# A change to a kernel

A Trainium2 kernel in Tile. Each change is traced through the code before it is run; then its result is given, and at the end why.

## The reference

~~~python
import numpy as np
def setup_inputs():
    m, k, n = 4096, 4096, 4096
    return {
        "a": np.random.randn(m, k).astype(np.float32),
        "b": np.random.randn(k, n).astype(np.float32),
        "alpha": np.float32(0.01),
    }
def reference(a: np.ndarray, b: np.ndarray, alpha: np.float32) -> np.ndarray:
    x = np.matmul(a, b)
    return np.where(x > 0, x, alpha * x)
import numpy as _np_drawn
_drawn = setup_inputs
def setup_inputs():
    _np_drawn.random.seed(242238721)
    return _drawn()
~~~

## The kernel

This version passes the check below. Parts that the changes do not touch are left out, as marked.

~~~python
from contextlib import ExitStack
import concourse.bass as bass
import concourse.tile as tile
from concourse import mybir
from concourse._compat import with_exitstack
from concourse.masks import make_identity
P = 128
DT = mybir.dt.float16
BF16 = mybir.dt.bfloat16
FP32 = mybir.dt.float32
U32 = mybir.dt.uint32
SQUARE = mybir.ActivationFunctionType.Square
I32 = mybir.dt.int32
ADD = mybir.AluOpType.add
SUB = mybir.AluOpType.subtract
# ... lines 16 to 22 left out
KC = 8
KW = KC * P
KU = 4
RUNS = [2, 1]
NT = 512
MT = 4
RM = MT * P
TURNS = [[0], [0, 1], [1, 2, 3], [2, 3]]
# ... lines 31 to 36 stand in the diff
@with_exitstack
def kernel_body(
    ctx: ExitStack,
    tc: tile.TileContext,
    a: bass.AP,
    b: bass.AP,
    alpha,
    out: bass.AP,
):
    nc = tc.nc
    M, K = a.shape
# ... lines 48 to 50 left out
    G = M // (2 * RM)
    J = N // (2 * NT)
    small_pool = ctx.enter_context(tc.tile_pool(name="small", bufs=1))
    a_pool = ctx.enter_context(tc.tile_pool(name="ablk", bufs=2))
    x_pool = ctx.enter_context(tc.tile_pool(name="x", bufs=3))
    b_pool = ctx.enter_context(tc.tile_pool(name="bblk", bufs=2))
    a16_pool = ctx.enter_context(tc.tile_pool(name="a16", bufs=3))
    c_pool = ctx.enter_context(tc.tile_pool(name="c", bufs=2))
    dram_pool = ctx.enter_context(tc.tile_pool(name="kept", bufs=1, space=bass.MemoryType.DRAM))
# ... lines 60 to 72 left out
    half = per * P // 2
# ... lines 74 to 79 left out
    for _ in range(11):
        nc.tensor.matmul(wp, w[:, :P], w, start=True, stop=True)
    at = {}
    bt = {}
    def new_a(g, h, u):
        if (g, h, u) not in at:
            tag = f"a{h + 1}{u // 2 + 1}"
            at[g, h, u] = a_pool.tile([P, KC // 2, RM, 2], DT, name=tag, tag=tag)
        return at[g, h, u]
    def new_b(j, u, nt):
        if (j, u, nt) not in bt:
            tag = f"b{u // 2 + 1}{nt + 1}"
            bt[j, u, nt] = b_pool.tile([P, KC, NT], DT, name=tag, tag=tag)
        return bt[j, u, nt]
    def load_a(row, k0, kw, tiles, to, dt=DT):
# ... lines 95 to 115 left out
    def pieces_a(g, h, u, urgent=False):
# ... lines 117 to 126 left out
        pieces = [piece(mt, tiles, r) for mt in range(0, MT, tiles) for r in range(RUNS[u])]
# ... lines 128 to 144 left out
    def b_rows(j, u, c, wide, nt=None, whole=False):
# ... lines 146 to 155 left out
    def a_cols(t, c, mt, is_plain=False):
        rows = slice(mt * P, (mt + 1) * P)
        return plain(t)[:, c, rows] if is_plain else t[:, c // 2, rows, c % 2]
    def new_bank(i):
        return psum_pool.tile([P, NT], FP32, name="ps", tag=f"ps{i}")
# ... lines 161 to 164 left out
    class Measure:
        def __init__(self, which, parts, pairs, room=None):
            self.which, self.parts, self.pairs, self.room = which, parts, pairs, room
            self.held = []
        def place(self, n):
            if self.room is not None:
                return self.room[n] if isinstance(self.room, list) else self.room[:, n]
            return a16_pool.tile([P, 2048], BF16, name="sq", tag="a16")
        def square(self, n):
            to = self.place(n)
            nc.scalar.activation(to, self.parts[n], SQUARE)
            self.held.append(to)
        def begin(self):
            for n in range(3):
                self.square(n)
        def end(self):
            total, *more = self.held
            nc.vector.tensor_add(total, total, more[0])
            self.square(3)
            nc.vector.tensor_add(total, total, more[1])
            nc.vector.tensor_add(total, total, self.held[3])
            fold(self.which, total, self.place(2), self.pairs)
    def fold(which, total, turned, pairs, weight=1.0):
# ... lines 188 to 204 left out
    class MeasureFirst(Measure):
        def end(self):
            for pairs, n in ((False, 0), (True, 2)):
                if n:
                    self.square(3)
                total = self.held[n]
                nc.vector.tensor_add(total, total, self.held[n + 1])
                fold(self.which, total, self.held[n + 1], pairs, 2.0)
    def halves(t):
        t = t.rearrange("p x y -> p (x y)") if len(t.shape) == 3 else t.rearrange("p c m e -> p (c m e)")
        return [t[:, :2048], t[:, 2048:]]
# ... lines 216 to 229 left out
    for i, (_, h, u, _, _) in enumerate(steps):
        made = pieces_a(0, h, u, i == 1) if i else []
        more = []
        if u not in seen:
            more = [lambda u=u, c=c, nt=nt: load_b(0, u, c, 2, nt)
# ... lines 235 to 241 left out
    part = {}
# ... lines 243 to 245 left out
    def spill(t, h, mt, banks):
        for nt in range(2):
            kept = part[h][:, mt, nt * NT:(nt + 1) * NT]
# ... lines 249 to 255 left out
    def leave_first(h, mt):
        kept = part[h][:, mt, :]
# ... lines 258 to 283 left out
    def turn_a(i, r, tiles):
        k = slice(r * rw, (r + 1) * rw)
        shared = r and tiles == 1
# ... lines 287 to 301 left out
        to = plain(a0)[:, r * per:(r + 1) * per, first * P:(i + tiles) * P]
        turned = turned.rearrange("p c t m -> p c (t m)")
        copy = nc.vector.tensor_copy if r else nc.scalar.copy
        copy(to, turned)
    def round_b(i):
        for nt, copy in ((0, nc.scalar.copy), (1, nc.vector.tensor_copy)):
# ... lines 308 to 310 left out
    late = []
    banks = {}
    open_bank = {"late": False}
    def mm0(mt, c, nt, stop=False):
# ... lines 315 to 324 left out
        for nt in range(2):
# ... lines 326 to 328 left out
        return next(m for m in range(len(order) - n) if order[n + 1 + m][0] == "b")
# ... lines 330 to 352 left out
    room = x_pool.tile([P, 4, KC // 2 * RM], BF16, name="room", tag="x")
    part[0] = x_pool.tile([P, MT, 2 * NT], FP32, name="part", tag="x")
    for fetch in fetches[1]:
        fetch()
    for nt in range(2):
        for mt, c in waiting:
            mm0(mt, c, nt, stop=c == KC - 1)
    turns[1][0](0, 1)
    for mt in range(MT):
# ... lines 362 to 368 left out
    c_rooms = [c_pool.tile([P, 2048], BF16, name="sq", tag=f"c{n % 2}") for n in range(4)]
    first_columns = [
        Measure(1, halves(bt[0, 0, nt]) + halves(bt[0, 1, nt]), False, places)
        for nt, places in enumerate((room, c_rooms))]
    for i in range(1, len(steps)):
        t, h, u, first, last = steps[i]
        head = 0 if not new[i] else KC // 2 if last else KC
# ... lines 376 to 379 left out
            head = KC // RUNS[u]
            groups = [([(mt, c) for mt in range(MT) for c in range(head)], None)]
        groups += [([(mt, c) for c in range(head, KC)], mt if last else None) for mt in range(MT)]
        following = turns[i + 1] if i + 1 < len(steps) else []
        where = [0, 3] if len(following) < 4 else range(4)
        if i > 1 and i + 1 < len(steps):
# ... lines 386 to 391 stand in the diff
        t, h, u, first, last = steps[i]
        if first:
            banks = {(mt, nt): new_bank(2 * mt + nt) for mt in range(MT) for nt in range(2)}
            if h not in part:
                part[h] = x_pool.tile([P, MT, 2 * NT], FP32, name="part", tag="x")
        for g, (todo, leaves) in enumerate(groups):
            for mt, c in todo:
                for nt in range(2):
                    mm(banks[mt, nt], h, u, mt, nt, c, first and c == 0, last and c == KC - 1)
            if i == 5 and g > 1:
                spill(t, h, leaves, banks)
            for piece, turn in enumerate(following):
                if where[piece] == g:
                    turn()
            if leaves is not None and (i != 5 or g == 1):
                spill(t, h, leaves, banks)
            if leaves is not None and t and i != 5:
                leave_first(h, leaves)
        if i == 3:
            for m in first_columns:
                m.begin()
# ... lines 413 to 428 stand in the diff
    def fetch_b(i, quads, ks):
        if i >= len(regions):
            return
# ... lines 432 to 439 stand in the diff
        half = u // 2
        t = b_pool.tile([P, KC, NT], DT, name="b", tag=f"b{half + 1}{nt + 1}")
# ... lines 442 to 449 stand in the diff
            nc.sync.dma_start(t.rearrange("p c n -> p (c n)"), kept_half[j][u - 2, nt])
        else:
            for c in range(0, KC, 4):
                nc.gpsimd.dma_start(t[:, c:c + 4, :], b_rows(j, u, c, 4, nt, g > 0))
            if j == CACHED:
                wide = KC // (RUNS + [1, 1])[u]
                for c in range(0, KC, wide):
                    nc.sync.dma_start(rows_of(kept[nt], u, c, wide, False), t[:, c:c + wide, :])
    have_b = {(0, u, nt): bt[1, u, nt] for u in range(2) for nt in range(2)}
    s = {}
    whole_s = {}
    first_a = at[0, 0, 0]
# ... lines 462 to 473 left out
    def new_s(g, name):
        t = whole_s[g, name] = x_pool.tile([P, 2, KC // 2, RM, 2], DT, name=name, tag="x")
        for k in range(2):
            s[g, name, k] = t[:, k]
        return t
# ... lines 479 to 492 left out
    def operand(g, name, k):
        if name[0] == "s":
            return s[g, name, k]
        return at[g, int(name[1]) - 1, 2 * (int(name[2]) - 1) + k]
# ... lines 497 to 518 left out
    def judge(line):
        ends = small_pool.tile([P, 3, 2], FP32, name="ends")
# ... lines 521 to 527 left out
        most, least, total, ok, more = (
            small_pool.tile([1, 2], FP32, name=name) for name in ("most", "least", "total", "ok", "more"))
        for t, n, op in ((most, 0, MAX), (least, 1, MIN), (total, 2, ADD)):
            nc.vector.tensor_reduce(t, by[:, n], axis=X, op=op)
        nc.vector.tensor_scalar(more, least, EVEN, None, op0=MULT)
        nc.vector.tensor_tensor(ok, most, more, LE)
        for t, limit, op in ((most, GREATEST, LE), (least, LEAST, GE), (total, 1e30, LE)):
            nc.vector.tensor_scalar(more, t, limit, None, op0=op)
            nc.vector.tensor_tensor(ok, ok, more, MULT)
        good = small_pool.tile([1, 1], I32, name="good")
        nc.vector.tensor_tensor(good, ok[:, :1], ok[:, 1:], MULT)
        yield good
# ... lines 540 to 546 stand in the diff
        (3, 0): (B22, [], None, None), (3, 3): (B22, [], None, None),
    }
    PRODUCTS = [("a11", 0, 0), ("a12", 1, 0), ("s2", 0, 0), ("s3", 0, 1), ("s1", 0, 0), ("a22", 1, 0), ("s4", 1, 1)]
# ... lines 550 to 557 stand in the diff
    def a_quarter(t):
        return t.rearrange("p (c m e) -> p c m e", m=HALF, e=2)
    def b_quarter(t):
        return t.rearrange("p (c n) -> p c n", n=HALF)
    def quarters_of_b(i, half, nt):
        return {(k, n): have_b[i, 2 * half + k, nt][:, :, n * HALF:(n + 1) * HALF]
                for k in range(2) for n in range(2)}
    def quarters_of_a(g, name):
        return {(h, k): operand(g, name, k)[:, :, h * HALF:(h + 1) * HALF, :] for h in range(2) for k in range(2)}
    def t3_of_b(y):
        nc.vector.tensor_tensor(y[0, 1], y[1, 1], y[0, 1], SUB)
    def sums_of_b(y, to, some=(2, 4, 1)):
        tt = nc.vector.tensor_tensor
        f = lambda n: b_quarter(to[n])
        if 2 in some:
            tt(f(2), y[0, 1], y[0, 0], ADD)
        if 4 in some:
            tt(f(4), y[1, 0], f(2), SUB)
        if 1 in some:
            tt(f(1), y[1, 1], f(2), SUB)
    def sums_of_a(g, name, room, some=(1, 2, 3, 4), made=None):
        x = {key: q.rearrange("p c m e -> p c (m e)") for key, q in quarters_of_a(g, name).items()}
        made = {} if made is None else made
        def make(n, x0, x1, op):
            if n not in some:
                return
            made[n] = room(n)
            f = lambda t: made[t].rearrange("p (c m) -> p c m", m=2 * HALF) if isinstance(t, int) else x[t]
            nc.vector.tensor_tensor(f(n), f(x0), f(x1), op)
            nc.sync.dma_start(kept_q[name][n - 1], made[n])
        make(1, (1, 0), (1, 1), ADD)
        make(2, 1, (0, 0), SUB)
        make(3, (0, 0), (1, 0), SUB)
        make(4, (0, 1), 2, SUB)
# ... lines 592 to 602 left out
    def sums_of_s3(g, some, room=None):
        x = {key: by_chunk(q) for key, q in quarters_of_a(g, "s3").items()}
        rooms = s3_rooms(g)
        sx = {n: by_chunk(room) for n, room in rooms.items()}
# ... lines 607 to 616 left out
    def load_sums(name, to, which, queue=nc.sync):
        for n in which:
            queue.dma_start(to[n], kept_q[name][n - 1])
    def quarter_product(xq, yq, to, first=False, by_row=False, banks=1):
        order = [(c, m) for c in range(KC) for m in range(2)]
        if by_row:
            order = [(c, m) for m in range(2) for c in range(KC)]
        for c, m in order:
            rows = slice(m * P, (m + 1) * P)
            nc.tensor.matmul(
                to[m], xq[:, c // 2, rows, c % 2], yq[:, c, :],
                start=first and c == 0 and m < banks, stop=c == KC - 1, skip_group_check=True,
            )
    def into(bank):
        return [bank[:, m * HALF:(m + 1) * HALF] for m in range(2)]
    def pair(bank):
        return bank.rearrange("p (m n) -> p m n", m=2)
    def new_a16(_=None):
        return a16_pool.tile([P, QUARTER], DT, name="q16", tag="a16")
    def load_s2(g, k, later=False):
        t = s[g, "s2", k]
        if later:
            nc.vector.memset(t[:, 0, :1, :1], 0.0)
        nc.sync.dma_start(t.rearrange("p c m e -> p (c m e)"), kept_s2[k])
    def keep_s2(g):
        for k in range(2):
            nc.sync.dma_start(kept_s2[k], s[g, "s2", k].rearrange("p c m e -> p (c m e)"))
    def next_a(g, h, half):
# ... lines 645 to 670 stand in the diff
            for mt, k, c in order:
                t = operand(g, name, k)
                nc.tensor.matmul(
                    banks[mt], a_cols(t, c, mt, t is first_a), B(half, nt, k)[:, c, :],
                    start=first and (k, c) == todo[0], stop=(k, c) == todo[-1], skip_group_check=not first,
                )
# ... lines 677 to 687 stand in the diff
            x = quarters_of_a(g, "s3")
            one, other, third, fourth = banks
            t = lambda n: b_quarter(tq[n])
            block = lambda r, n: pairs[r][:, :, n * HALF:(n + 1) * HALF]
            quarter_product(x[0, 1], b[1, 0], into(fourth), True)
            quarter_product(x[0, 0], b[0, 0], into(one), True)
            nc.scalar.copy(block(0, 0), pair(one))
            quarter_product(x[1, 1], t(4), into(third), True)
            nc.scalar.copy(block(1, 0), pair(third))
            quarter_product(sx[2], t(2), into(one))
            nc.scalar.copy(block(0, 1), pair(one))
# ... lines 699 to 704 left out
        def fourth_by_seeds(banks, tq, sx, sq, late, pairs):
            b = quarters_of_b(i, 0, 1)
            x = quarters_of_a(g, "s3")
            chain, shared, one, other = banks
# ... lines 709 to 721 left out
            nc.scalar.copy(one, chain)
            nc.scalar.copy(block(1, 1), pair(chain))
            quarter_product(sx[4], b[1, 1], into(other))
            nc.scalar.copy(block(0, 1), pair(other))
            sq[4] = sq["room"] = late
            load_sums("a22", sq, (4,))
            quarter_product(x[1, 1], t(4), into(one))
            nc.scalar.copy(block(1, 0), pair(one))
            return [(block(r, 1), pair(shared)) for r in (1, 0)]
        def fifth_in_quarters(y, banks, tq, sx, pairs, between):
            b = quarters_of_b(i, 0, 0)
# ... lines 733 to 754 stand in the diff
            quarter_product(a_quarter(sx[1]), t(1), into(shared), True)
            room = copied(1, 0, shared)
            next(between)
            for r in (0, 1):
# ... lines 759 to 764 stand in the diff
        def sixth_in_quarters(pairs, banks, v_pairs, v, y, tq, sq):
            b = quarters_of_b(i, 1, 0)
            x = quarters_of_a(g, "a22")
            chain, shared, one, other = banks
            t = lambda n: b_quarter(tq[n])
            sx = lambda n: a_quarter(sq[n])
            next_t, next_s = {}, {}
            y7 = quarters_of_b(i, 1, 1)
            def more(r, n, t):
                block = pairs[r][:, :, n * HALF:(n + 1) * HALF]
                nc.vector.tensor_add(block, pair(t), block)
            def following(n, room=None):
                next_s[n] = new_a16() if room is None else room
# ... lines 778 to 784 stand in the diff
            leave(v_pairs, 1, 1)
            quarter_product(sx(2), t(2), into(chain))
            nc.scalar.copy(other, chain)
            following(2)
            sums_of_b(y7, next_t, (2,))
            quarter_product(x[0, 1], b[1, 0], into(one))
            more(0, 0, one)
            for r in (0, 1):
                more(r, 1, shared)
            next_t[4] = tq[2]
            if not final:
                sums_of_b(y7, next_t, (4,))
            quarter_product(sx(3), b[0, 1], into(chain))
            nc.scalar.copy(one, chain)
            more(1, 1, chain)
            following(1, sq.get("last"))
            quarter_product(sx(4), b[1, 1], into(other))
            more(0, 1, other)
            following(3, sq.get("room"))
            quarter_product(x[1, 1], t(4), into(one))
            more(1, 0, one)
# ... lines 806 to 835 stand in the diff
            x = quarters_of_a(g, "s4")
            t = lambda n: b_quarter(tq[n])
# ... lines 838 to 844 stand in the diff
            quarter_product(x[0, 0], b[0, 0], ones, True, banks=2)
# ... lines 846 to 855 stand in the diff
                nc.scalar.copy(part(kept[m], 1), ones[m])
# ... lines 857 to 865 stand in the diff
            for m in range(2):
# ... lines 867 to 875 stand in the diff
            for to, bank in zip(acc, banks):
                nc.vector.tensor_add(to, bank, to)
        def add_v():
            for to, more in zip(u2_pairs, v_pairs):
                f = lambda t: t.rearrange("p m n -> p (m n)")
                nc.vector.tensor_add(f(to), f(to), f(more))
        def leave(pairs, h, nt, some=(0, 1)):
            for r, t in enumerate(pairs):
# ... lines 884 to 900 left out
        def fetch_a(h, half, n):
            if n == 0:
                coming["rows", h, half] = small_pool.tile([P, 16], FP32, name="rows", tag=f"rows{half}")
            coming[h, half][n][0]()
        def square_a(h, half, n):
            square_rows(coming[h, half][n][1].held[0], n, coming["rows", h, half])
            if n == MT - 1:
                rows_made.append(coming["rows", h, half])
        def turn_a_in(h, half, n):
            coming[h, half][n][1]()
            square_a(h, half, n)
        def bring_a(h, half, some=range(MT)):
            if turning:
# ... lines 914 to 950 stand in the diff
            if have_t2:
                break
            b_sum(B(0, 1, k), B(1, 1, k), B(0, 1, k), SUB)
# ... lines 954 to 965 stand in the diff
            next(judged)
# ... lines 967 to 976 stand in the diff
            b_sum(B(1, 0, ks[0]), B(1, 0, ks[0]), B(0, 0, ks[0]), SUB)
            t3_of_b(quarters_of_b(i, 0, 1))
            bring_a(0, 0, [1, 2])
        u1_pairs, _ = keep(z, side)
        leave(u1_pairs, 0, 0)
        if g:
            bring_a(0, 0, [3])
        if in_fourth:
            for k in ks:
                b_sum(B(1, 0, k), B(1, 0, k), B(0, 0, k), SUB)
        if final:
# ... lines 988 to 990 left out
        if i == 0:
            sum_a(g, "s4")
        for k in [] if in_fourth else ks[1:] if turning and g else ks:
            b_sum(B(1, 0, k), B(1, 0, k), B(0, 0, k), SUB)
        if turning and g:
            for n in range(3):
                fetch_a(0, 1, n)
        if first_of_group and g:
            keep_x21(g, "s4")
# ... lines 1000 to 1006 stand in the diff
        if late_ones:
            late_ones[0].begin()
# ... lines 1009 to 1015 stand in the diff
            tq, sx4 = {2: t[:, 0], 4: t[:, 1], 1: t[:, 2]}, t[:, 3]
            sums_of_b(quarters_of_b(i, 0, 1), tq, (2, 4, 1))
# ... lines 1018 to 1024 stand in the diff
                if len(halves_of) == 1:
                    b_sum(to, x1, to, SUB)
                else:
                    nc.vector.tensor_tensor(to, x1, to, SUB)
# ... lines 1029 to 1037 stand in the diff
            sq = {4: t[:, 3]}
# ... lines 1039 to 1045 stand in the diff
            else:
# ... lines 1047 to 1086 stand in the diff
            parts = fourth_by_seeds(z, tq, {**s3_rooms(g), 4: a_quarter(late)}, sq, late, v_pairs)
            for to, bank in parts:
                nc.vector.tensor_add(to, bank, to)
            add_v()
            tq = t6
            sums_of_b(y6, tq, (4,))
        elif turning and g:
            v_pairs, v, parts = fourth_in_quarters(z, tq, {**s3_rooms(g), 4: a_quarter(sx4)})
            if turning:
                for n in range(3):
                    turn_a_in(0, 1, n)
            for n, (to, bank) in enumerate(parts):
                nc.vector.tensor_add(to, bank, to)
# ... lines 1100 to 1106 stand in the diff
            product(3, z, True)
            v_pairs, v = keep(z, side)
        if in_quarters and first_of_group:
            tq = {2: t[:, 0], 1: t[:, 1], 4: t[:, 2]}
        fetch_b(i + 1, [(0, 1)], (1, 0) if in_fourth else (0, 1) if turning and g else ks)
        if turning:
            new_s(g + 1, "s2")
# ... lines 1114 to 1121 left out
            load_x21(g, "s4")
        for m in late_ones[1:]:
            m.begin()
            m.end()
        if in_quarters and first_of_group:
            t3_of_b(quarters_of_b(i, 1, 0))
            sums_of_b(quarters_of_b(i, 1, 0), tq)
            t3_of_b(quarters_of_b(i, 1, 1))
            add_v()
        if not in_fourth:
            product(4, y, False)
# ... lines 1133 to 1139 stand in the diff
            leave(v_pairs, 1, 1)
        if turning:
            for n in range(1, MT):
                turn_a_in(1, 0, n)
            note_rows(1)
        if fifth:
            fifth = measure(i + 1, *fifth)
            fifth.begin()
            fifth.end()
        if not in_fourth:
            fetch_b(i + 1, [(0, 0)], ks)
# ... lines 1151 to 1164 left out
        if sixth:
            sixth = measure(i + sixth[0], *sixth)
            sixth.begin()
            sixth.end()
        if turning:
            note_rows()
            fetch_a(1, 1, 3)
            coming[1, 1][3][1]()
            for name in ("s1", "s2"):
                sum_a(g + 1, name)
# ... lines 1175 to 1188 stand in the diff
            fetch_b(i + 1, [(1, 1)], ks)
            kept_c, _ = keep(y, side)
            if turning:
                square_a(1, 1, 3)
            leave(kept_c, 0, 1)
        side = 1 - side
    back = dram_pool.tile([MT, P, NT], FP32, name="back")
    about_to_leave = 2 * regions[-1][0], 2 * regions[-1][1] + 1
    with tc.If(even == 0):
        for m in range(M // RM):
# ... lines 1199 to 1207 left out
            for n in range(N // NT):
                banks = [new_bank(n % 2 * 4 + mt) for mt in range(MT)]
# ... lines 1210 to 1229 left out
    for to, t in last:
# ... lines 1231 to 1259 left out
~~~

## The check

Each version is built for the chip and then run in the instruction-level simulator with its race detector on. The run must end, and the outputs must be finite and agree with the reference within bounds. A version can fail by a data race, a semaphore race, a deadlock, NaN or inf, wrong values, a read of memory that it has not written, or a refusal by the build. The simulator fills memory that was never written with NaN and refuses most reads of bytes that still belong to an earlier tile. Tile gives a tile its slot at its first write; tiles of one tag take their slots in the order in which the code first writes them, while other ready work may be reordered; a deadlock over slots is found when the kernel is built.

## Change 1, to the kernel above

~~~diff
--- before.py
+++ after.py
@@ -31,6 +31,7 @@
 CACHED = 2
 LAST = 1
 OTHERS = (0, 3)
+KEPT_T = {CACHED: 1, 0: 2, 3: 2}
 EVEN = 4.0
 GREATEST = 1e7
 LEAST = 1.0
@@ -386,6 +387,7 @@
             for fetch in fetches[i + 1]:
                 fetch()
         if i == 5:
+            first_measure.end()
             for u, nt in ((u, nt) for u in range(2) for nt in range(2)):
                 for c in range(0, KC, 4):
                     load_b(1, u, c, 4, nt)
@@ -413,16 +415,19 @@
         if i == 4:
             for m in first_columns:
                 m.end()
+            first_measure = Measure(0, halves(at[0, 1, 0]) + halves(at[0, 1, 1]), True, room)
+            first_measure.begin()
         if i == 5:
             for mt in range(MT):
                 leave_first(h, mt)
         if i == 5:
-            first_measure = Measure(0, halves(at[0, 1, 0]) + halves(at[0, 1, 1]), True, room)
-            first_measure.begin()
+            last_columns = Measure(1, halves(bt[0, 2, 0]) + halves(bt[0, 3, 0]), False, c_rooms)
+            last_columns.begin()
         if i == 6:
-            first_measure.end()
+            last_columns.end()
     kept = dram_pool.tile([2, KU * KW, NT], DT, name="kept")
-    kept_t = {name: dram_pool.tile([2, P, KC * NT], DT, name=f"kept_{name}") for name in ("t3", "t2")}
+    kept_t = {(name, j): dram_pool.tile([2, P, KC * NT], DT, name=f"kept_{name}_{j}")
+              for name in ("t3", "t2") for j in KEPT_T}
     kept_half = {j: dram_pool.tile([2, 2, P, KC * NT], DT, name=f"kept_half{j}") for j in (LAST, *OTHERS)}
     regions = [(0, j) for j in range(1, J)]
     regions += [(g, j) for g in range(1, G) for j in ([2, 0, 3, 1] if g < G - 1 else [2, 0, 1, 3])]
@@ -432,8 +437,8 @@
         for half, nt in quads:
             for k in ks:
                 fetch_unit(i, 2 * half + k, nt)
-    def move_t(name, t, k, out, queue=nc.sync):
-        ends = kept_t[name][k], t.rearrange("p c n -> p (c n)")
+    def move_t(name, j, t, k, out, queue=nc.sync):
+        ends = kept_t[name, j][k], t.rearrange("p c n -> p (c n)")
         queue.dma_start(*(ends if out else ends[::-1]))
     def fetch_unit(i, u, nt, later=False):
         g, j = regions[i]
@@ -442,8 +447,8 @@
         have_b[i, u, nt] = t
         if later:
             nc.vector.memset(t[:, :1, :1], 0.0)
-        if g > 1 and j == CACHED and (half, nt) == (0, 1):
-            move_t("t3", t, u, False)
+        if g > KEPT_T.get(j, G) and (half, nt) == (0, 1):
+            move_t("t3", j, t, u, False)
         elif g and j == CACHED:
             nc.sync.dma_start(t, rows_of(kept[nt], u, 0, KC, True))
         elif half and (g and j == LAST or g > 1 and j in OTHERS):
@@ -540,7 +545,7 @@
     A11, A12, A22 = (0, 0, 0), (0, 0, 1), (0, 1, 1)
     B11, B12, B21, B22 = ((1, half, nt) for half in range(2) for nt in range(2))
     EARLY = {
-        (1, 3): [B11], (2, 0): [B21], (2, 3): [B21], (2, 1): [B12], (3, 1): [B11, B21],
+        (1, 3): [B11], (1, 1): [B11], (2, 3): [B21], (2, 1): [B12], (3, 1): [B21],
     }
     MEASURED = {
         (0, 1): (None, [A11, B22], B12, B11), (0, 2): (B21, [B22, A22], B12, A12),
@@ -550,8 +555,8 @@
     HALF = NT // 2
     QUARTER = KC * HALF
     kept_s2 = dram_pool.tile([2, P, KC * RM], DT, name="kept_s2")
-    kept_q = {name: dram_pool.tile([4, P, QUARTER], DT, name=f"kept_q{name}") for name in ("a22", "s4", "s1")}
-    FIFTH = {(1, 0), (1, 3), (2, 0), (2, 3), (3, 0), (3, 1), (3, 3)}
+    kept_q = {name: dram_pool.tile([4, P, QUARTER], DT, name=f"kept_q{name}") for name in ("a22", "s4", "s1", "a11")}
+    FIRST = {(2, 3), (3, 1), (3, 3)}
     kept_s3 = dram_pool.tile([P, QUARTER], DT, name="kept_s3")
     kept_x21 = {name: dram_pool.tile([P, QUARTER], DT, name=f"kept_x{name}") for name in ("a22", "s4")}
     side = 0
@@ -645,26 +650,42 @@
         made = [p for k in range(2) for p in pieces_a(g, h, 2 * half + k)]
         return made
     in_quarters = False
+    Y, Z = [4, 5, 6, 7], [0, 1, 2, 3]
     for i, (g, j) in enumerate(regions):
         ks = (1, 0) if in_quarters else (0, 1)
         late_s2 = in_quarters
         final = i == len(regions) - 1
         turning = i + 1 < len(regions) and regions[i + 1][0] != g
         B = lambda half, nt, k: have_b[i, 2 * half + k, nt]
-        ybank = 0 if i % 2 == 0 else 4
-        zbank = 4 - ybank
+        in_first = (g, j) in FIRST
+        if in_first:
+            shared_bank = Z[1]
+            Y, Z = [Z[2], Z[3], Y[0], Z[0]], [Y[1], Y[2], Z[1], Y[3]]
+        else:
+            Y, Z = Z, Y
         def keep_half():
             for nt in range(2):
                 for k in ks:
                     nc.sync.dma_start(kept_half[j][k, nt], B(1, nt, k).rearrange("p c n -> p (c n)"))
         def product(n, banks, first):
             name, half, nt = PRODUCTS[n]
+            if in_first:
+                for k in ks:
+                    for q in (0, 1, 3, 2):
+                        for c in range(KC):
+                            for m, to in enumerate(into(banks[q])):
+                                nc.tensor.matmul(
+                                    to, a_cols(operand(g, name, k), c, q // 2 * 2 + m),
+                                    B(half, nt, k)[:, c, q % 2 * HALF:(q % 2 + 1) * HALF],
+                                    start=False, stop=(k, c) == (ks[-1], KC - 1), skip_group_check=True,
+                                )
+                return
             ks_here = (0, 1) if n == 0 and second_of_group else ks
             todo = [(k, c) for k in ks_here for c in range(KC)]
             order = [(mt, k, c) for k, c in todo for mt in range(MT)]
-            if n == 0 or n == 2 and in_fourth:
+            if n == 0:
                 order[-16:] = [(mt, k, c) for mt in range(MT) for k, c in todo[-4:]]
-            elif n == 1 or n == 4 and in_fourth:
+            elif n == 1:
                 order[:16] = [(mt, k, c) for mt in range(MT) for k, c in todo[:4]]
             if n == 0 and late_s2:
                 order = [(mt, k, c) for k in ks_here for mts in ((0, 1), (2, 3)) for c in range(KC) for mt in mts]
@@ -677,11 +698,22 @@
         def new_c(side):
             pairs = [c_pool.tile([P, 2, NT], FP32, name="c", tag=f"c{side}") for _ in range(2)]
             return pairs, [pairs[mt // 2][:, mt % 2, :] for mt in range(MT)]
+        def onto(y, r, n):
+            if in_first:
+                return into(y[2 * r + n])
+            return [y[2 * r + m][:, n * HALF:(n + 1) * HALF] for m in range(2)]
+        def pieces(pairs, banks):
+            if in_first:
+                return [(pairs[q // 2][:, :, q % 2 * HALF:(q % 2 + 1) * HALF], pair(banks[q])) for q in range(4)]
+            return [(pairs[mt // 2][:, mt % 2, :], banks[mt]) for mt in range(MT)]
         def keep(banks, side):
             pairs, kept = new_c(side)
-            for mt in range(MT):
-                nc.scalar.copy(kept[mt], banks[mt])
+            for to, bank in pieces(pairs, banks):
+                nc.scalar.copy(to, bank)
             return pairs, kept
+        def add_pieces(pairs, banks):
+            for to, bank in pieces(pairs, banks):
+                nc.vector.tensor_add(to, bank, to)
         def fourth_in_quarters(banks, tq, sx):
             pairs, kept = new_c(side)
             b = quarters_of_b(i, 0, 1)
@@ -733,22 +765,25 @@
             x = quarters_of_a(g, "s1")
             chain, shared = banks[:2]
             t = lambda n: b_quarter(tq[n])
-            onto = lambda r, n: [y[2 * r + m][:, n * HALF:(n + 1) * HALF] for m in range(2)]
+            onto_y = lambda r, n: onto(y, r, n)
             def copied(r, n, bank):
                 room = pairs[r][:, :, n * HALF:(n + 1) * HALF]
                 nc.scalar.copy(room, pair(bank))
                 return room
             def more(r, n, room):
-                for m, to in enumerate(onto(r, n)):
+                if in_first:
+                    nc.vector.tensor_add(pair(y[2 * r + n]), pair(y[2 * r + n]), room)
+                    return
+                for m, to in enumerate(onto_y(r, n)):
                     nc.vector.tensor_add(to, to, room[:, m])
-            quarter_product(x[0, 1], b[1, 0], onto(0, 0))
+            quarter_product(x[0, 1], b[1, 0], onto_y(0, 0))
             quarter_product(x[0, 0], b[0, 0], into(chain), True)
             one = copied(0, 0, chain)
-            quarter_product(a_quarter(sx[4]), b[1, 1], onto(0, 1))
+            quarter_product(a_quarter(sx[4]), b[1, 1], onto_y(0, 1))
             next(between)
             quarter_product(a_quarter(sx[2]), t(2), into(chain))
             other = copied(0, 1, chain)
-            quarter_product(x[1, 1], t(4), onto(1, 0))
+            quarter_product(x[1, 1], t(4), onto_y(1, 0))
             more(0, 0, one)
             more(0, 1, other)
             next(between)
@@ -759,6 +794,10 @@
                 more(r, 1, room)
             quarter_product(a_quarter(sx[3]), b[0, 1], into(chain))
             last = copied(1, 1, chain)
+            if in_first:
+                more(1, 0, last)
+                more(1, 1, last)
+                return
             for m in range(2):
                 to = pair(y[2 + m])
                 nc.vector.tensor_add(to, to, last[:, m].unsqueeze(1).to_broadcast([P, 2, HALF]))
@@ -778,7 +817,7 @@
                 load_sums("s4", next_s, (n,), nc.scalar)
             quarter_product(x[0, 0], b[0, 0], into(chain), True)
             nc.scalar.copy(one, chain)
-            add(v, y)
+            add_pieces(v_pairs, y)
             quarter_product(sx(1), t(1), into(shared), True)
             following(4)
             next_t[2] = tq[1]
@@ -806,30 +845,83 @@
             next_t[1] = tq[4]
             sums_of_b(y7, next_t, (1, 4) if final else (1,))
             return next_t, next_s
-        def seventh_in_quarters(y, one, other, tq, sq):
+        def seventh_in_quarters(y, one, other, tq, sq, between):
             pairs, kept = new_c(side)
             b = quarters_of_b(i, 1, 1)
             x = quarters_of_a(g, "s4")
             t = lambda n: b_quarter(tq[n])
             sx = lambda n: a_quarter(sq[n])
             block = lambda r, n: pairs[r][:, :, n * HALF:(n + 1) * HALF]
-            onto = lambda r, n: [y[2 * r + m][:, n * HALF:(n + 1) * HALF] for m in range(2)]
-            quarter_product(x[0, 1], b[1, 0], onto(0, 0))
+            quarter_product(x[0, 1], b[1, 0], onto(y, 0, 0))
             quarter_product(x[0, 0], b[0, 0], into(one), True)
             nc.scalar.copy(block(0, 0), pair(one))
-            quarter_product(sx(4), b[1, 1], onto(0, 1))
-            quarter_product(x[1, 1], t(4), onto(1, 0))
+            quarter_product(sx(4), b[1, 1], onto(y, 0, 1))
+            next(between)
+            quarter_product(x[1, 1], t(4), onto(y, 1, 0))
+            next(between)
             quarter_product(sx(2), t(2), into(one))
             nc.scalar.copy(block(0, 1), pair(one))
+            next(between)
             quarter_product(sx(1), t(1), into(other), True)
+            next(between)
             nc.vector.tensor_add(block(0, 1), pair(other), block(0, 1))
             quarter_product(sx(3), b[0, 1], into(one))
+            next(between)
             for n in (1, 0):
                 nc.scalar.copy(block(1, n), pair(one))
             nc.vector.tensor_add(block(1, 1), pair(other), block(1, 1))
-            for mt in range(MT):
-                nc.vector.tensor_add(kept[mt], y[mt], kept[mt])
+            add_pieces(pairs, y)
             return pairs
+        def nothing():
+            while True:
+                yield
+        def for_the_first(tq, sq, first_t, first_s):
+            y1 = quarters_of_b(i + 1, 0, 0)
+            tt = nc.vector.tensor_tensor
+            f = lambda n: b_quarter(first_t[n])
+            first_s[1] = new_a16()
+            load_sums("a11", first_s, (1,))
+            yield
+            first_s[2] = tq[4]
+            load_sums("a11", first_s, (2,))
+            yield
+            first_t[3], first_t[2] = new_a16(), tq[2]
+            tt(f(3), y1[1, 1], y1[0, 1], SUB)
+            tt(f(2), f(3), y1[0, 0], ADD)
+            yield
+            first_t[1], first_s[3] = new_a16(), tq[1]
+            tt(f(1), y1[1, 1], f(2), SUB)
+            load_sums("a11", first_s, (3,))
+            yield
+            first_s[4] = sq[3]
+            load_sums("a11", first_s, (4,))
+            yield
+        def first_in_quarters(y, shared, z, tq, sq):
+            room = new_c(side)[0][1][:, :, :HALF]
+            b = quarters_of_b(i, 0, 0)
+            x = quarters_of_a(g, "a11")
+            one, other, third, chain = y
+            t = lambda n: b_quarter(tq[n])
+            sx = lambda n: a_quarter(sq[n])
+            quarter_product(x[0, 0], b[0, 0], into(chain), True)
+            nc.scalar.copy(one, chain)
+            quarter_product(sx(1), t(1), into(shared), True)
+            nc.scalar.copy(room, pair(shared))
+            tq[4] = new_a16()
+            nc.vector.tensor_tensor(t(4), b[1, 0], t(2), SUB)
+            quarter_product(sx(2), t(2), into(chain))
+            nc.scalar.copy(other, chain)
+            quarter_product(x[0, 1], b[1, 0], into(one))
+            nc.scalar.copy(z[0], one)
+            quarter_product(sx(3), t(3), into(chain))
+            nc.scalar.copy(third, chain)
+            nc.vector.tensor_add(pair(chain), pair(chain), room)
+            quarter_product(sx(4), b[1, 1], into(other))
+            nc.vector.tensor_add(pair(other), pair(other), room)
+            quarter_product(x[1, 1], t(4), into(third))
+            z[2] = new_bank(Z[2])
+            for to, bank in ((3, chain), (1, other), (2, third)):
+                nc.scalar.copy(z[to], bank)
         def seventh_at_the_end(y, one, other, tq, sq, one_more):
             pairs, kept = new_c(side)
             b = quarters_of_b(i, 1, 1)
@@ -838,7 +930,7 @@
             sx = lambda n: a_quarter(sq[n])
             block = lambda r, n: pairs[r][:, :, n * HALF:(n + 1) * HALF]
             part = lambda t, n: t[:, n * HALF:(n + 1) * HALF]
-            onto = lambda r, n: [part(y[2 * r + m], n) for m in range(2)]
+            of_y = lambda mt, n: onto(y, mt // 2, n)[mt % 2]
             ones = [part(bank, 0) for bank in (one, one_more)]
             def more(mt, n, bank):
                 nc.vector.tensor_add(part(kept[mt], n), bank, part(kept[mt], n))
@@ -846,10 +938,10 @@
             for m in range(2):
                 nc.scalar.copy(part(kept[m], 0), ones[m])
             for mt in (2, 3):
-                nc.scalar.copy(part(kept[mt], 1), part(y[mt], 1))
-            quarter_product(x[0, 1], b[1, 0], onto(0, 0))
+                nc.scalar.copy(part(kept[mt], 1), of_y(mt, 1))
+            quarter_product(x[0, 1], b[1, 0], onto(y, 0, 0))
             for mt in range(2):
-                more(mt, 0, part(y[mt], 0))
+                more(mt, 0, of_y(mt, 0))
             leaky(block(0, 0))
             quarter_product(sx(2), t(2), ones)
             for m in range(2):
@@ -857,9 +949,9 @@
             quarter_product(sx(1), t(1), into(other), True)
             for r in (1, 0):
                 nc.vector.tensor_add(block(r, 1), pair(other), block(r, 1))
-            quarter_product(sx(4), b[1, 1], onto(0, 1))
+            quarter_product(sx(4), b[1, 1], onto(y, 0, 1))
             for mt in range(2):
-                more(mt, 1, part(y[mt], 1))
+                more(mt, 1, of_y(mt, 1))
             leaky(block(0, 1))
             even = nc.values_load(good[0:1, 0:1], min_val=0, max_val=1)
             quarter_product(sx(3), b[0, 1], ones, by_row=True)
@@ -867,9 +959,9 @@
                 more(2 + m, 1, ones[m])
                 nc.scalar.copy(part(kept[2 + m], 0), ones[m])
             leaky(block(1, 1))
-            quarter_product(x[1, 1], t(4), onto(1, 0), by_row=True)
+            quarter_product(x[1, 1], t(4), onto(y, 1, 0), by_row=True)
             for mt in (2, 3):
-                more(mt, 0, part(y[mt], 0))
+                more(mt, 0, of_y(mt, 0))
                 leaky(part(kept[mt], 0))
             return even, [(place(g, 0, mt, j, 1), kept[mt]) for mt in range(MT)]
         def add(acc, banks):
@@ -914,37 +1006,45 @@
                 for n in some:
                     fetch_a(h, half, n)
                     turn_a_in(h, half, n)
-        y = [new_bank(ybank + mt) for mt in range(MT)]
-        z = [new_bank(zbank + mt) for mt in range(MT)]
+        y = [new_bank(Y[mt]) for mt in range(MT)]
+        z = [None if in_first and mt == 2 else new_bank(Z[mt]) for mt in range(MT)]
         middle, late_ones, fifth, sixth = MEASURED.get((g, j), (None, [], None, None))
         middle = middle and measure(i, *middle)
         late_ones = [measure(i, *x) for x in late_ones]
         first_of_group = i == 0 or regions[i - 1][0] != g
         in_quarters = g > 0 and not turning
         in_fourth = in_quarters and not first_of_group
-        in_fifth = (g, j) in FIFTH
+        next_first = not final and regions[i + 1] in FIRST
         second_of_group = in_fourth and regions[i - 2][0] != g
         early = [measure(i, *block) for block in EARLY.get((g, j), [])]
-        for m in early[:1]:
+        at_once, afterwards = ([], early) if in_first else (early[:1], early[1:])
+        for m in at_once:
             m.begin()
         if first_of_group and g:
             keep_s2(g)
-        product(0, y, True)
+        if in_first:
+            shared = new_bank(shared_bank)
+            first_in_quarters(y, shared, z, first_t, first_s)
+            new_s(g, "s2")
+            load_s2(g, ks[0])
+        else:
+            product(0, y, True)
         if second_of_group:
             sums_of_s3(g, (2,))
-        for m in early[:1]:
+        for m in at_once:
             m.end()
-        for mt in range(MT):
-            nc.scalar.copy(z[mt], y[mt])
-        if second_of_group and g in [of for of, _ in FIFTH]:
+        if not in_first:
+            for mt in range(MT):
+                nc.scalar.copy(z[mt], y[mt])
+        if second_of_group:
             sums_of_a(g, "s1", new_a16)
-        for m in early[1:]:
+        for m in afterwards:
             m.begin()
-        have_t2 = g > 1 and j == CACHED
+        have_t2 = g > KEPT_T.get(j, G)
         if have_t2:
             for k in ks:
                 t = have_b[i, k, 0] = b_pool.tile([P, KC, NT], DT, name="b", tag="b11")
-                move_t("t2", t, k, False, nc.scalar)
+                move_t("t2", j, t, k, False, nc.scalar)
         if middle:
             middle.begin()
         for k in ks:
@@ -954,12 +1054,12 @@
             if late_s2 and k == ks[0]:
                 load_s2(g, ks[1], True)
             b_sum(B(0, 0, k), B(0, 1, k), B(0, 0, k), ADD)
-            if g == 1 and j == CACHED:
-                move_t("t3", B(0, 1, k), k, True)
-                move_t("t2", B(0, 0, k), k, True)
+            if g == KEPT_T.get(j):
+                move_t("t3", j, B(0, 1, k), k, True)
+                move_t("t2", j, B(0, 0, k), k, True)
         if middle:
             middle.end()
-        for m in early[1:]:
+        for m in afterwards:
             m.end()
         if final:
             judged = judge(a16_pool.tile([1, P * 6], FP32, name="line", tag="a16"))
@@ -967,10 +1067,16 @@
         if g == 1 and j in OTHERS:
             keep_half()
         note_rows()
+        a11_sums = first_of_group and g in [of for of, _ in FIRST]
+        made = {}
+        if a11_sums:
+            sums_of_a(g, "a11", new_a16, (1, 2, 3), made)
         if first_of_group:
             sum_a(g, "s3")
             if g:
                 sum_a(g, "s4")
+        if a11_sums:
+            sums_of_a(g, "a11", new_a16, (4,), made)
         bring_a(0, 0, range(1 if g else 4))
         product(1, z, False)
         if turning and g:
@@ -1000,7 +1106,7 @@
             sums_of_a(g, "s4", new_a16)
         if not g:
             bring_a(0, 1)
-        if in_fifth:
+        if in_fourth:
             s5 = {n: new_a16() for n in (4, 2, 1)}
             load_sums("s1", s5, (4, 2, 1))
         product(2, y, False)
@@ -1009,7 +1115,7 @@
         u2_pairs, u2 = keep(y, 1 - side)
         if g:
             t = x_pool.tile([P, 4, QUARTER], DT, name="q", tag="x")
-        if in_fifth:
+        if in_fourth:
             s5[3] = t[:, 3]
             load_sums("s1", s5, (3,))
         if turning and g:
@@ -1018,7 +1124,7 @@
             nc.sync.dma_start(sx4, kept_s3)
         for k in ks:
             halves_of = [slice(None)]
-            if in_fifth and k == ks[1]:
+            if in_fourth and k == ks[1]:
                 halves_of = [slice(n * HALF, (n + 1) * HALF) for n in range(2)]
             for n in halves_of:
                 to, x1 = B(0, 0, k)[:, :, n], B(1, 1, k)[:, :, n]
@@ -1029,9 +1135,6 @@
             if in_fourth and k == ks[0]:
                 y7 = quarters_of_b(i, 0, 1)
                 t3_of_b(y7)
-                if not in_fifth:
-                    tq = {n: new_a16() for n in (2, 1)}
-                    sums_of_b(y7, tq, (2, 1))
         if late_ones:
             late_ones[0].end()
         if in_quarters and first_of_group:
@@ -1039,7 +1142,7 @@
             sums_of_a(g, "a22", lambda n: sq.setdefault(n, sq[4] if n == 4 else new_a16()))
             sq["room"] = t[:, 3]
             keep_x21(g, "a22")
-        z = [new_bank(zbank + mt) for mt in range(MT)]
+        z = [new_bank(Z[mt]) for mt in range(MT)]
         def s3_fourth(room):
             if second_of_group:
                 sums_of_s3(g, (4,), room)
@@ -1047,40 +1150,30 @@
                 nc.sync.dma_start(room, kept_s3)
         if in_fourth:
             y6 = quarters_of_b(i, 1, 0)
-            if in_fifth:
-                t5 = {2: t[:, 0], 1: t[:, 1], 4: t[:, 2]}
-                y5 = quarters_of_b(i, 0, 0)
-                t3_of_b(y5)
-                sums_of_b(y5, t5)
-                tq, sq = {}, {}
-                def for_the_fourth():
-                    tq[2] = new_a16()
-                    sums_of_b(y7, tq, (2,))
-                    yield
-                    tq[1] = new_a16()
-                    sums_of_b(y7, tq, (1,))
-                    s3_fourth(t[:, 0])
-                    yield
-                    sq[1] = new_a16()
-                    load_sums("a22", sq, (1,))
-                    tq[4] = t[:, 2]
-                    sums_of_b(y7, tq, (4,))
-                    yield
-                v_pairs, v = new_c(side)
-                fifth_in_quarters(y, z, t5, s5, v_pairs, for_the_fourth())
-                z = [new_bank(zbank + n) for n in (2, 3, 1, 0)]
-                t6 = {2: t[:, 1], 1: t[:, 3], 4: t[:, 2]}
-                late = t[:, 0]
-            else:
-                tq[4], late = t[:, 0], t[:, 3]
-                s3_fourth(late)
+            t5 = {2: t[:, 0], 1: t[:, 1], 4: t[:, 2]}
+            y5 = quarters_of_b(i, 0, 0)
+            t3_of_b(y5)
+            sums_of_b(y5, t5)
+            tq, sq = {}, {}
+            def for_the_fourth():
+                tq[2] = new_a16()
+                sums_of_b(y7, tq, (2,))
+                yield
+                tq[1] = new_a16()
+                sums_of_b(y7, tq, (1,))
+                s3_fourth(t[:, 0])
+                yield
+                sq[1] = new_a16()
+                load_sums("a22", sq, (1,))
+                tq[4] = t[:, 2]
                 sums_of_b(y7, tq, (4,))
-                t6 = {2: t[:, 1], 1: t[:, 2], 4: t[:, 0]}
-                sq = {1: new_a16()}
-                load_sums("a22", sq, (1,))
-                product(4, y, False)
-                v_pairs, v = new_c(side)
-            fetch_b(i + 1, [(0, 0)], (1, 0) if in_fifth else ks)
+                yield
+            v_pairs, v = new_c(side)
+            fifth_in_quarters(y, z, t5, s5, v_pairs, for_the_fourth())
+            z = [new_bank(Z[n]) for n in (2, 3, 1, 0)]
+            t6 = {2: t[:, 1], 1: t[:, 3], 4: t[:, 2]}
+            late = t[:, 0]
+            fetch_b(i + 1, [(0, 0)], (1, 0))
             t3_of_b(y6)
             sums_of_b(y6, t6, (2, 1))
             t3_of_b(quarters_of_b(i, 1, 1))
@@ -1100,7 +1193,7 @@
             if turning:
                 add_v()
             if turning:
-                z = [new_bank(zbank + mt) for mt in range(MT)]
+                z = [new_bank(Z[mt]) for mt in range(MT)]
                 for mt in range(MT):
                     nc.scalar.copy(z[mt], u2[mt])
         else:
@@ -1133,7 +1226,7 @@
         if turning:
             new_s(g + 1, "s1")
         if in_quarters:
-            banks = [new_bank(zbank + n) for n in range(MT)]
+            banks = [new_bank(Z[n]) for n in range(MT)]
             tq, sq = sixth_in_quarters(u2_pairs, banks, v_pairs, v, y, tq, sq)
         else:
             add(v, y)
@@ -1175,14 +1268,17 @@
         if in_quarters:
             if first_of_group:
                 sums_of_s3(g, (1, 3))
-            rest = y, new_bank(zbank + 3), new_bank(zbank + 2), tq, sq
+            rest = y, new_bank(Z[3]), new_bank(Z[2]), tq, sq
             if final:
-                even, last = seventh_at_the_end(*rest, new_bank(zbank + 1))
+                even, last = seventh_at_the_end(*rest, new_bank(Z[1]))
             else:
-                kept_c = seventh_in_quarters(*rest)
+                first_t, first_s = {}, {}
+                between = for_the_first(tq, sq, first_t, first_s) if next_first else nothing()
+                kept_c = seventh_in_quarters(*rest, between)
                 fetch_b(i + 1, [(1, 1)], (1, 0))
-                new_s(g, "s2")
-                load_s2(g, 1)
+                if not next_first:
+                    new_s(g, "s2")
+                    load_s2(g, 1)
                 leave(kept_c, 0, 1)
         else:
             product(6, y, False)
~~~

### Trace

1. Hunks in order.
- `KEPT_T = {2:1, 0:2, 3:2}`.
- The first measure moves one step earlier; `last_columns` squares `bt[0,2,0]`, `bt[0,3,0]` into `c_rooms`.
- `kept_t` is keyed by (name, j); `move_t` and the fetch condition follow.
- `EARLY` is rearranged; `kept_q` gains "a11"; `FIRST` replaces `FIFTH`.
- Bank lists `Y`, `Z` replace `ybank`, `zbank`; `product` gets a quarter layout.
- `onto`, `pieces`, `add_pieces`; the fifth, sixth and seventh use them.
- `for_the_first` and `first_in_quarters` are new (tags a16, x, c, ps).
- The region head, a11 sums, unconditional fifth and delayed s2 change.

2. Is any `in_fourth` region outside the old FIFTH? With G=4, J=4, the groups run 2,0,3,1 (g=1,2) and 2,0,1,3 (g=3). Non-turning and not first gives (1,0),(1,3),(2,0),(2,3),(3,0),(3,1),(3,3): exactly the old set. The deleted branch was dead.

3. Banks. i=0: the swap gives Y=0..3, Z=4..7, as before. At a FIRST region Y becomes [Z2,Z3,Y0,Z0] and Z becomes [Y1,Y2,Z1,Y3]: eight distinct banks. `shared_bank` is old Z1, which equals new Z[2]; `z[2]` is None until `z[2] = new_bank(Z[2])`, after shared was last read by `nc.scalar.copy(room, pair(shared))`. Tag order agrees with use, so no slot cycle.

4. Do the seeded banks have their written-bits set? ScalarE writes do not set them (Trainium skill, "PSUM — Partial Sum Buffer"), and a matmul without start adds only where they are set. `one` is old Z2, the previous seventh's `other`: started, then both halves written. `other` is old Z3, its `one`: likewise. `third` is old Y0, fully written. `chain` and `shared` start here: m=0 clears the bank, m=1 at c=0 overwrites, so all 512 columns end set. z[0], z[1], z[3] are old Y1, Y2, Y3. For (3,3) after (3,1) the same reasoning holds. Closed.

5. Algebra. `f3=y11-y01`, `f2=f3+y00`, `f1=y11-f2`, `t4=b10-t2`; the sums of a are S1..S4. chain=P1; one=P1+P2; chain+=S2T2, copied to other; chain+=S3T3, copied to third; chain+=P5 gives C22; other+=S4·b11+P5 gives C12; third+=x11·t4 gives C21. Every copy sits before the next addition to its source. Indices 0..3 = 2r+n match `pieces` and the q loop in `product` (rows q//2*2+m, columns q%2).

6. Who writes the operands before `first_in_quarters`? After the sixth, seventh's tq is {2:t3,4:t1,1:t2}; sq has 4 and 2 in a16, 3 in t0, 1 in a16.
- next 1, after sx(4): `new_a16` takes sq[4]'s slot.
- next 2, after t(4): `first_s[2]=tq[4]`.
- next 3, after sx(2),t(2): `new_a16`, `first_t[2]=tq[2]`.
- next 4, after sx(1),t(1): `new_a16`, `first_s[3]=tq[1]`.
- next 5, after sx(3): `first_s[4]=sq[3]`.
Five nexts, five yields. Each reused room's last reader is already emitted, so WAR edges exist. `tq[4] = new_a16()` in the first product follows the sx(1),t(1) product, whose a16 tiles are free. At most three live: no deadlock. The y1 units were fetched by `fetch_b(i + 1, [(0, 0)], (1, 0))`.

7. Is kept_q["a11"] written? `a11_sums` runs at (2,2) and (3,2), before (2,3), (3,1), (3,3). It makes 1,2,3 in three slots; sum 4 takes the slot of sum 1, read only by make 2 and its store, and reads `made[2]`, passed through `made`. a11 remains the operand of later first products. The body of `sum_a` is left out; PRODUCTS still needs a11, a12 and a22, so nothing printed suggests that a11 is overwritten.

8. x pool. The old s2 load took t's slot at the region's end. Now t lives into the first product, so `new_s(g,"s2")` moves after it; `load_s2(g, ks[0])`, then the later load of ks[1] with ks=(1,0). Both halves are loaded before `product(2, ...)`.

9. c pool. `room = new_c(side)[0][1][:, :, :HALF]` writes one fp32 tile of tag c{side}; its pair is never written and takes no slot. The earlier u2 tiles of that tag finish in the previous region, and u1 comes later. The vector adds each take one PSUM and one SBUF input, which is legal.

10. Could the measure in an `in_first` region exhaust a16? `afterwards` holds three a16 tiles until after `middle.end()`, so a middle measure in the same region would cycle. MEASURED holds (0,1),(0,2),(3,0),(3,3); the afterwards regions are (2,3) and (3,1). No overlap. (1,1) uses the at-once path, as (2,1) does. Coverage for j=0 B21 and j=1 B11 stays single.

11. Group-zero measures. Is at[0,1,1] complete after step 4? `steps` is left out; first columns of u 0,1 are measured from step 3, and `leave_first(h, ...)` at step 5 ends the turn of u 1,2,3, which fits u 0,1 having finished for both h by step 3. Nothing printed contradicts it. `last_columns` reads u 2,3 after step 5 and uses the four c rooms; `first_columns` finished at step 4. A c tile taken by `leave_first` would cycle, but its first line keeps `part[h]` in place; the rest is left out.

12. KEPT_T. j=2 writes at g=1 and reads at g=2,3; j=0,3 write at g=2 and read at g=3; j=1 uses default 4, never. T3 and T2 are stored right after their b_sums. At (3,3) t2 replaces B(0,0) after the first product has read the raw block, and the later B21−T2 and B22−T2 want T2.

13. Fifth and seventh in the new layout. `more` adds room to `pair(y[2r+n])`; `last` goes to (1,0) and (1,1), as the broadcast did over both halves of rows 2,3. `of_y` gives the same blocks. `add_pieces` replaces `add(v, y)` in matching order.

14. Forecast: no fault was found. The riskiest access is the unstarted accumulation onto ScalarE seeds in permuted banks; full-bank starts in the previous seventh (`into(one), True`, `into(other), True`) close it for the first product's `one` and `other`, and the old Y banks are fully written. The remaining doubt lies in the left-out `steps`, `sum_a` and `leave_first`. A pass is expected.

Verdict before the run: it passes the check (chance of passing: 82 in 100).

### Result

The version read memory that it had not written, or went out of bounds.

~~~text
RuntimeError: Attempt to read data for sbuf tensor s2_10561 (id: 545) accessed memory that's potentially conflicting with
  - q_10105 (line 1117, id: 526)
~~~

## Trying a fix

The message says that a read of tile `s2_10561` touched bytes still owned by `q_10105`, the x-pool tile of line 1117: part of `s2` was never written. `new_s(g, "s2")` is followed by a load of one half, k=1. The other half comes from `load_s2(g, ks[1], True)` inside the b_sum loop, below `if have_t2: break`. Formerly `have_t2` held only for j=2, first of its group, where `late_s2` is false. The new `have_t2 = g > KEPT_T.get(j, G)` also holds at (3,0) and (3,3), where `late_s2` is true. The break then skips the load of half 0, and `product(2, y, False)` reads it. A repair can issue that load on the break path. Placing it there leaves all other regions' order alone and covers both places.

~~~diff
--- before.py
+++ after.py
@@ -1050,4 +1050,6 @@
         for k in ks:
             if have_t2:
+                if late_s2:
+                    load_s2(g, ks[1], True)
                 break
             b_sum(B(0, 1, k), B(1, 1, k), B(0, 1, k), SUB)
~~~

Both halves of `s2` are now written before `product(2, y, False)` at (3,0) and (3,3); at j=2 `late_s2` is false, so nothing changes there. The load goes into a tile whose slot is already held, so no tile or slot is added. What remains is what the stop hid: values of the permuted banks and of the reloaded T2 and T3 in group 3. The algebra and stores recount correctly, so a pass is likelier than not. Chance of passing: 86 in 100.

The patched version passed the check.

The pass confirms that the skipped load was the fault and that no second fault which this check can see lay behind it; the patched version was not run on a chip. The patch cures the fault: both halves of `s2` are loaded at (3,0) and (3,3). It gives up no part of the change, and the printed code shows no other place to mend.

## Why change 1 failed

The deciding rule, that most reads of bytes that still belong to an earlier tile are refused, comes from the check. Before the change `g > 1 and j == CACHED` held only for (2,2) and (3,2), each after a turning region, so `late_s2` was false there and the break skipped no load. On a chip the product would use stale numbers: harm by the code's own data flow (not run).

The trace in hindsight. Step 8 went wrong. It said "then the later load of ks[1] with ks=(1,0). Both halves are loaded before `product(2, ...)`", assuming that the loop over `ks` reaches that load. Step 12 found that j=0 and j=3 read kept sums at g=3, hence that `have_t2` is true there, but checked only T2 and T3. It never asked what else the break skips. Joining the two steps for (3,0) would have shown one half written and two read. Step 14 put the doubt in left-out lines although the fault was fully printed.

To carry over. When a change makes a flag true in more loop trips, read everything that its branch or `break` skips, and for each newly included region check that whatever a skipped line would have written is either written by other code before it is read, or not needed there.
